# A change to a kernel

A Trainium2 kernel in raw Bass. Each change is traced through the code before it is run; then its result is given, and at the end why.

## The inputs

From the reference program:

~~~python
D_MODEL = 1024
BATCH = 1
SEQ = 512
DEPTH = 1
CHUNK = 64
Q_BLOCK = 128
MIX_WIDTH = D_MODEL
POOL_WIDTH = MIX_WIDTH // 2
POOL_WINDOWS = (2, 4, 8, 16)
POOL_GROUPS = len(POOL_WINDOWS)
POOL_GROUP_DIM = POOL_WIDTH // POOL_GROUPS
ATTN_WIDTH = MIX_WIDTH - POOL_WIDTH
DIFF_HEAD_DIM = 64
V_HEAD_DIM = 2 * DIFF_HEAD_DIM
N_DIFF_HEADS = ATTN_WIDTH // V_HEAD_DIM
IN_WIDTH = POOL_WIDTH + 3 * ATTN_WIDTH
D_FF = 2816
CONV_WIDTH = 3
ROPE_THETA = 10000.0
EPS = 1e-6
PLE_DIM = 256
ATT_HEADS = 8
ATT_HEAD_DIM = 64
KV_LATENT = 128
IDX_HEADS = 8
IDX_HEAD_DIM = 64
TOPK_MAX = 256
ATT_SCALE = ATT_HEAD_DIM ** -0.5
IDX_W_SCALE = (IDX_HEADS ** -0.5) * (IDX_HEAD_DIM ** -0.5)
REL_BUCKETS = 32
REL_MAX_DIST = 128
HG_HEADS = 4
HG_KEY_DIM = 128
HG_VAL_DIM = 128
ATT_WIDTH = ATT_HEADS * ATT_HEAD_DIM
IDX_Q_WIDTH = IDX_HEADS * IDX_HEAD_DIM
HG_KW = HG_HEADS * HG_KEY_DIM
HG_VW = HG_HEADS * HG_VAL_DIM
N_IN = sum(IN_SPLITS)
_drawn_inputs = setup_inputs
def setup_inputs(seed=0):
    out = dict(first_inputs(seed))
    for name, value in second_inputs(seed + 1).items():
        if name != "x":
            out[name + "_2"] = value
    return out
def setup_inputs(seed=0):
    import zlib
    import numpy as np
    out = dict(_drawn_inputs(seed))
    spreads = {}
    factors = {'lambda_k2': 6.949,
     'conv_b': 2.762,
     'rel_bias_2': 4.572,
     'kv_norm_g_2': 3.614,
     'kidx_norm_g_2': 3.128,
     'b_gate_2': 8.0,
     'ffn2_pre_g_2': 2.889,
     'ffn2_post_g_2': 4.305,
     'ple_pre_g_2': 18.262,
     'hgrn_lb_2': 3.087,
     'hgrn_norm_g_2': 4.877,
     'ple_post_g_2': 3.143}
    for name, (base, spread) in spreads.items():
        noise = np.random.default_rng([zlib.crc32(name.encode()), seed]).standard_normal(out[name].shape)
        drawn = base * np.exp(spread * noise) if base else spread * noise
        out[name] = __import__('jax').numpy.asarray(drawn.astype(out[name].dtype))
    for name, factor in factors.items():
        out[name] = (out[name] * factor).astype(out[name].dtype)
    return out
~~~

## The kernel

This version passes the check below. Parts that the changes do not touch are left out, as marked.

~~~python
from contextlib import ExitStack
import numpy as np
import concourse.bass as bass
from concourse import mybir
F32 = mybir.dt.float32
F32R = mybir.dt.float32r
BF16 = mybir.dt.bfloat16
I32 = mybir.dt.int32
ALU = mybir.AluOpType
ACT = mybir.ActivationFunctionType
AX_X = mybir.AxisListType.X
P = 128
T = 512
D = 1024
DC = D // P
FF = 2816
FC = FF // P
QB = T // P
EPS = 1e-6
HEADS = 4
DSA_HEADS = 8
DIFF_SCALE = 64 ** -0.5
# ... lines 23 to 38 left out
PARAMS = {}
# ... lines 40 to 46 left out
    PARAMS[_name] = (_at, _n)
    _at += _n
N_PARAMS = _at
# ... lines 50 to 59 left out
UNIT = {}
_at = 0
for _name, _n, _c in STAGES:
    UNIT[_name] = (_at, _n, _c)
# ... lines 64 to 67 left out
def spread(first_tile, end_tile, rates):
    steps, at, end = [], first_tile * DC, end_tile * DC
    for rate in rates:
        pieces, left = [], min(rate, end - at)
        while left:
            n = min(left, DC - at % DC)
            pieces.append((at // DC, at % DC, at % DC + n))
            at, left = at + n, left - n
        steps.append(pieces)
    assert at == end, (at, end)
    return steps
# ... lines 79 to 102 left out
_tiles("down1", 0, DC)
_tiles("up2", 0, AUX_BANKS, AUX_BANKS, BANKS)
_tiles("up2", AUX_BANKS, 2 * FC)
# ... lines 106 to 142 left out
IDX_STEPS = [(i, h) for i in (3, 2, 1) for h in range(DSA_HEADS)]
AFTER2 = {n: [] for n in range(len(TILES2))}
AFTER2[3].append(("stat", "ckv"))
AFTER2[4].append(("spread", "ckv"))
AFTER2[5] += [("stat", "kidx"), ("wturn", 0)]
AFTER2[6] += [("spread", "kidx"), ("ckvtok", 0)]
for _t in range(4):
    AFTER2[8 + _t] += [("qlat", 2 * _t), ("qlat", 2 * _t + 1)]
# ... lines 151 to 157 stand in the diff
            _aux(*_ev)
for _a in range(DSA_STEPS + 4):
    if _a < DSA_STEPS:
        _aux("logit", _a)
# ... lines 162 to 169 left out
STAT = {n: i for i, n in enumerate(
    ["norm1"] + [f"head{h}" for h in range(4)] + ["norm2", "final1", "pre1", "post1", "mixpre", "ckv", "kidx"]
    + [f"hgrn{h}" for h in range(4)] + ["postmix", "pre2", "post2", "plepre", "plepost"])}
SUM = {n: i for i, n in enumerate(n for n in (m.replace("head0", "head").replace("hgrn0", "hgrn") for m in STAT)
# ... lines 174 to 179 stand in the diff
                  ("pre2", 8), ("p", 2), ("plepre", 8)):
    SPLIT[_name] = _at
    _at += _n
def bucket(dist):
# ... lines 184 to 218 left out
def two_blocks(nc, ins, spill, bias_rows, out):
    with ExitStack() as ctx:
# ... lines 221 to 240 left out
        a_hi = keep("a_hi", [P, DC, T], F32R)
        y_at = keep.at[0]
        a_lo = keep("a_lo", [P, DC, T], F32R)
# ... lines 244 to 247 left out
        par = keep("par", [P, N_PARAMS])
        ident = keep("ident", [P, P])
        ones = keep("ones", [P, P])
        sum_sq = keep("sum_sq", [P, T])
        sq = keep("sq", [P, 2, T])
        chunk = keep("chunk", [P, 2, T])
        root = keep("root", [P, 4 * QB])
        inverse = keep("inverse", [P, 4 * QB])
        diagonal = keep("diagonal", [P, T])
        rstd = keep("rstd", [P, T])
        rstd_mix = keep("rstd_mix", [P, T])
        gate = keep("gate", [P, T])
        val = keep("val", [P, T])
        silu = keep("silu", [P, T])
        small = keep("small", [P, 64])
        lam_in = keep("lam_in", [P, 4, 64])
        y = placer(y_at, room_at)("y", [P, DC, T])
# ... lines 265 to 270 stand in the diff
        count = r1("count", [P, 4, PAD])
        cos = r1("cos", [P, T])
        sin = r1("sin", [P, T])
        q1 = r1("q1", [P, HEADS, T])
# ... lines 275 to 312 left out
        score = [tri] + [r2(f"score{i}", [P, (i + 1) * P]) for i in range(1, QB)]
# ... lines 314 to 345 left out
        bank = [ctx.enter_context(nc.psum_tensor(f"bank{i}", [P, T], F32)) for i in range(8)]
        stat_bank = bank[7]
# ... lines 348 to 353 left out
        def tile_read(stage, i):
            return tile_sem(stage, i), TILE[stage, i][1] + 1
# ... lines 356 to 363 left out
        def prm(name, i=0, rows=P):
            return par[0:rows, PARAMS[name][0] + i:PARAMS[name][0] + i + 1]
        def sem(name):
            return ctx.enter_context(nc.semaphore(name))
# ... lines 368 to 375 left out
        total_ready = sem("total_ready")
        root_ready = sem("root_ready")
        head_summed = sem("head_summed")
        diagonal_ready = sem("diagonal_ready")
        spread_ready = sem("spread_ready")
# ... lines 381 to 386 stand in the diff
        act_ready = sem("act_ready")
        x_ready = sem("x_ready")
        y_ready = sem("y_ready")
        x_loaded = [sem(f"x_loaded{k}") for k in range(DC)]
# ... lines 391 to 438 left out
        def _(sp):
            def load_unit(src, u, slot, size):
                sp.dma_start(raw[:, slot, 0:size], src).then_inc(raw_loaded[slot], 16)
            def load_stage(name):
                first, n, blocks = UNIT[name]
                src = ins["w_" + name]
# ... lines 445 to 483 left out
        def _(pool):
            def split_unit(u, size, it=0, per_loop=0):
                slot, half = u % SLOTS, u % SLOTS
                hi, lo, src = w_hi[:, half, 0:size], w_lo[:, half, 0:size], raw[:, slot, 0:size]
                pool.wait_ge(unit_high, u + 1 + it * per_loop)
                pool.tensor_tensor(lo, src, hi.bitcast(F32), ALU.subtract).then_inc(unit_split, 1)
# ... lines 490 to 502 left out
            def make_diff(e):
# ... lines 504 to 509 left out
                src = run[:, h % 2, max(0, l - 6), :].rearrange("p (n c) -> p n c", c=2 * b)
# ... lines 511 to 522 left out
            for a in range(DSA_STEPS + 4):
                if a < DSA_STEPS:
# ... lines 525 to 533 left out
                    pool.tensor_tensor(bias_mask[a % 2][:, 0:end], t_bias[:, h % 2, first_col:first_col + end],
                                       score[i][:, :], ALU.add).then_inc(bias_mask_ready, 1)
# ... lines 536 to 543 left out
        def _(pe):
            mm = nc.tensor.matmul
            def wait(pair):
                pe.wait_ge(pair[0], pair[1])
# ... lines 548 to 569 left out
            def fill(stage, pieces):
                for t, c0, c1 in pieces:
                    u, dst = UNIT[stage][0] + t, tile_bank(stage, t)
                    if c0 == 0:
                        wait_bank(stage, t)
                        pe.wait_ge(unit_split, u + 1)
                    for c in range(c0, c1):
                        cols = slice(c * P, (c + 1) * P)
                        wh, wl = w_hi[:, u % SLOTS, cols], w_lo[:, u % SLOTS, cols]
                        mm(dst[:, :], wh, a_hi[:, c, :], start=(c == 0), stop=False)
                        mm(dst[:, :], wh, a_lo[:, c, :], start=False, stop=False)
                        step = mm(dst[:, :], wl, a_hi[:, c, :], start=False, stop=(c == DC - 1))
                    if c1 == DC:
                        step.then_inc(unit_done, 1)
            def aux_wait(*name):
                n = AUX[name]
                if n >= AUX_BANKS:
                    pe.wait_ge(aux_free[n % AUX_BANKS], n // AUX_BANKS)
                return bank[BANKS + n % AUX_BANKS]
            def sum_columns(source, column=0):
                for j in range(QB):
                    step = mm(stat_bank[:, column + j:column + j + 1], source[:, j * P:(j + 1) * P], ones[:, 0:1],
                              start=True, stop=True)
                return step
            def stat_bank_free(name):
# ... lines 595 to 601 stand in the diff
                pe.wait_ge(head_sq, h + {"head": 1, "hgrn": 7}[group])
                if h == 0:
                    stat_bank_free(group + "0")
                sum_columns(sq[:, h % 2, :], QB * h).then_inc(total_ready if h == HEADS - 1 else head_summed, 1)
            def spread(name):
                pe.wait_ge(diagonal_ready, STAT[name] + 1)
                stat_bank_free(name)
                mm(stat_bank[:, :], ones[:, :], diagonal[:, :], start=True, stop=True).then_inc(spread_ready, 1)
            def total_x(name):
                sum_x(name)
                spread(name)
            def first_three(stage, split, hi=a_hi, lo=a_lo, spread_after=()):
                first = UNIT[stage][0]
                for i in range(3):
                    wait_bank(stage, i)
                pe.wait_ge(unit_split, first + 3)
                for k in range(DC):
                    pe.wait_ge(act_ready, SPLIT[split] + k + 1)
                    for i in range(3):
                        dst, cols = tile_bank(stage, i), slice(k * P, (k + 1) * P)
                        wh, wl = w_hi[:, (first + i) % SLOTS, cols], w_lo[:, (first + i) % SLOTS, cols]
                        mm(dst[:, :], wh, hi[:, k, :], start=(k == 0), stop=False)
                        mm(dst[:, :], wh, lo[:, k, :], start=False, stop=False)
                        step = mm(dst[:, :], wl, hi[:, k, :], start=False, stop=(k == DC - 1))
                        if k == DC - 1:
                            step.then_inc(unit_done, 1)
                    if spread_after and k == 0:
                        sum_head("head", HEADS - 1)
                    if k in spread_after:
                        spread(f"head{spread_after.index(k)}")
            def first_tiles(stage, split, summed=False):
                if summed:
                    sum_x(split)
                first_three(stage, split)
                if not summed:
                    sum_x(split)
# ... lines 638 to 648 stand in the diff
                        unit_blocks(first + j, blocks, tile_bank(stage, j), 0, a_hi, a_lo, True, True, it, 4)
            def down(stage, turn):
                first = UNIT[stage][0]
                with pe.Fori(0, DC // 4) as it:
                    for at, i in enumerate(DOWN_ORDER):
# ... lines 654 to 656 left out
                        if j == 0:
                            pe.wait_ge(hidden_ready, FC * turn + (half + 1) * DOWN_CHUNKS)
                        unit_blocks(first + at, DOWN_CHUNKS, tile_bank(stage, j),
                                    half * DOWN_CHUNKS, h_hi, h_lo, half == 0, half == 1, it, 8)
            def aux1(t):
                name = aux_of_tile1(t)
                dst = aux_wait(*name)
                wait(tile_read("proj1", t))
# ... lines 665 to 674 left out
            sum_x("norm1")
            for a in range(ATT_STEPS + 2):
                if a == 0:
                    fill("proj1", [(3, 0, 4)])
                    spread("norm1")
                    fill("proj1", [(3, 4, 7)])
                    for t in range(LEAD1):
                        aux1(t)
                if a < ATT_STEPS:
# ... lines 684 to 693 stand in the diff
                    fill("proj1", FILL1[a])
                    for t in AUX1[a]:
                        aux1(t)
                if 1 <= a <= ATT_STEPS:
                    dst = aux_wait("turn", a - 1)
# ... lines 699 to 703 left out
                if a < 2:
                    dst = aux_wait("bias", a)
# ... lines 706 to 723 left out
                if a == ATT_STEPS:
                    for g in range(len(WINDOWS)):
                        dst = aux_wait("pool", g)
                        pe.wait_ge(pool_ready, g + 1)
                        mm(dst[:, :], pool_w[:, g, :], pool_d[:, g, :], start=True, stop=True).then_inc(aux_ready, 1)
            first_three("wo", "mix1", spread_after=(1, 2, 3, 4))
            for i in range(3, DC):
# ... lines 731 to 737 stand in the diff
            pe.wait_ge(const2_loaded, 16 * 3)
            for i in range(AUX_BANKS):
                wait(tile_read("up2", i))
            for n in range(LEAD2):
                if n == 0:
                    first_tiles("proj2", "mixpre")
                if n > 3:
                    project("proj2", n)
                for kind, m in AFTER2[n]:
                    if kind == "stat":
                        pe.wait_ge(head_sq, 5 + (m == "kidx"))
                        stat_bank_free(m)
                        sum_columns(sq[:, int(m == "kidx"), :]).then_inc(total_ready, 1)
                    elif kind == "spread":
                        spread(m)
                    elif kind == "wturn":
                        dst = aux_wait(kind, m)
                        wait(tile_read("proj2", 2))
# ... lines 756 to 759 left out
                    elif kind == "ckvtok":
                        dst = aux_wait(kind, m)
# ... lines 762 to 765 left out
                    elif kind == "qlat":
                        dst = aux_wait(kind, m)
                        wait(tile_read("proj2", 7 + m // 2))
# ... lines 769 to 771 left out
                    elif kind == "vturn":
                        dst = aux_wait(kind, m)
                        wait(tile_read("proj2", 11 + m))
# ... lines 775 to 778 left out
                    else:
                        dst = aux_wait(kind, m)
                        i, h = IDX_STEPS[m]
                        pe.wait_ge(norm_ready, 2)
                        wait(tile_read("proj2", 3 + h // 2))
# ... lines 784 to 786 left out
            for a in range(DSA_STEPS + 4):
                if a < DSA_STEPS:
                    h, i = a // QB, a % QB
                    end = (i + 1) * P
                    dst = aux_wait("logit", a)
# ... lines 792 to 794 left out
                if 2 <= a < DSA_STEPS + 2:
                    b = a - 2
                    dst = aux_wait("turn2", b)
# ... lines 798 to 888 left out
            for i in range(DC):
# ... lines 890 to 892 left out
                if i == 0:
                    pe.wait_ge(act_ready, SPLIT["p"] + 2)
# ... lines 895 to 907 left out
        def _(act):
            fn = nc.scalar.activation
            def wait(pair):
                act.wait_ge(pair[0], pair[1])
            def unit_high_part(u, it=0, per_loop=0):
                if u >= LAST_UNIT:
                    return
                slot, size = u % SLOTS, BLOCKS_OF[u] * P
                act.wait_ge(raw_loaded[slot], 16 * (u // SLOTS + 1) + it * (16 * per_loop // SLOTS))
                fn(w_hi[:, slot, 0:size], raw[:, slot, 0:size], ACT.Copy).then_inc(unit_high, 1)
            def units_done(v, it=0, per_loop=0):
                act.wait_ge(unit_done, v + it * per_loop)
                if v + 2 not in EARLY:
                    unit_high_part(v + 2, it, per_loop)
            def tile_finished(stage, i):
                first = UNIT[stage][0]
                if not stage.startswith("down"):
                    units_done(first + i + 1)
                    return
                group = first + 8 * (i // 4)
                if i % 4 == 0:
                    for n in range(4):
                        units_done(group + n + 1)
                units_done(group + 5 + i % 4)
            def last_tile_finished(stage):
# ... lines 933 to 944 stand in the diff
                    root_ready, 1)
            def square_head(group, h, src):
                if h >= 2:
                    act.wait_ge(head_summed, h - 1 + (3 if group == "hgrn" else 0))
                fn(sq[:, h % 2, :], src[:, h, :], ACT.Square).then_inc(head_sq, 1)
            def high(c, dst):
                act.wait_ge(chunk_ready, c + 1)
                fn(dst, chunk[:, c % 2, :], ACT.Copy).then_inc(hi_ready, 1)
            def scaled_high(g, k):
                fn(a_hi[:, k, :], x[:, k, :], ACT.Copy, scale=prm(g, k)).then_inc(hi_ready, 1)
            def scaled_highs(stage, g, before, units):
                for k in range(DC):
                    act.wait_ge(x_ready, before + k + 1)
                    scaled_high(g, k)
                    square(stage, k, x[:, k, :], (x_ready, before + k + 1))
                    if k == 3:
                        unit_high_part(UNIT[units][0] + 3)
                take_root(stage, D)
                for n in range(2):
                    units_done(UNIT[units][0] + n + 1)
# ... lines 965 to 967 left out
            def keep_branch(stage, square_stage):
                for k in range(DC):
# ... lines 970 to 974 left out
                    fn(y[:, k, :], tile_bank(stage, k)[:, :], ACT.Copy).then_inc(tile_sem(stage, k), 1)
            for dst, name in ((rot[:, :], "c_rot"), (pool_w[:, :, :], "pool_w"), (count[:, :, :], "c_count"),
                              (onehot[:, :], "c_onehot"), (rel[:, :], "rel")):
                src = ins[name].rearrange("p (g c) -> p g c", g=4) if name == "c_count" else ins[name]
                act.dma_start(dst, src).then_inc(const1_loaded, 16)
# ... lines 980 to 998 left out
            def keep_tile1(t):
# ... lines 1000 to 1006 left out
                fn(unrot[:, r % 2, :], tile_bank("proj1", t)[:, :], ACT.Copy).then_inc(tile_sem("proj1", t), 1)
# ... lines 1008 to 1015 left out
            for a in range(ATT_STEPS + 2):
                if a < ATT_STEPS:
# ... lines 1018 to 1023 left out
                    for n in range(2):
                        act.wait_ge(neg_max, 2 * a + n + 1)
                        s = 2 * (a % 2) + n
                        fn(prob[:, a % 2, n, 0:end], aux_bank("score", a, n)[:, 0:end], ACT.Exp,
                           bias=small[:, 8 + s:9 + s], scale=DIFF_SCALE,
                           accum_out=small[:, 12 + s:13 + s]).then_inc(aux_sem("score", a, n), 1)
# ... lines 1030 to 1034 left out
                if 1 <= a <= ATT_STEPS:
                    act.wait_ge(aux_ready, AUX["turn", a - 1] + 1)
                    n = ((a - 1) % QB + 1) * P
                    fn(attn_t[:, (a - 1) % 2, 0:n], aux_bank("turn", a - 1)[:, 0:n], ACT.Copy).then_inc(
                        aux_sem("turn", a - 1), 1)
                if a < 2:
                    act.wait_ge(aux_ready, AUX["bias", a] + 1)
                    cols = slice(0, T) if a == 0 else slice(T, BIAS_COLS)
                    fn(bias_slot[:, cols], aux_bank("bias", a)[0:DSA_HEADS, 0:cols.stop - cols.start],
                       ACT.Copy).then_inc(aux_sem("bias", a), 1)
                if a == 1:
                    wait(aux_read("bias", 0))
                    wait(aux_read("bias", 1))
                    act.dma_start(bias_rows, bias_slot[:, :].rearrange("h (o c) -> h o c", o=1).broadcast_to(
                        [DSA_HEADS, P, BIAS_COLS])).then_inc(bias_out, 16)
                if a >= 2 and (a - 2) % QB == QB - 1:
                    h = (a - 2) // QB
                    act.wait_ge(head_ready, h + 1)
                    fn(o1[:, h, :], tile_bank("attn", h)[:, :], ACT.Copy).then_inc(tile_sem("attn", h), 1)
                    wait(tile_read("attn", h))
                    if h == 0:
                        act.wait_ge(sum_added, DC)
# ... lines 1057 to 1072 left out
            def silu_pairs(i, it=0, per_loop=0):
                first = UNIT["up1"][0]
                for j in (i, i + 1):
                    units_done(first + 2 * j + 1, it, 2 * per_loop)
                    units_done(first + 2 * j + 2, it, 2 * per_loop)
# ... lines 1078 to 1080 left out
            with act.Fori(0, FC // 2 - 2) as it:
                silu_pairs(2, it, 2)
            silu_pairs(FC - 2)
            for k in range(DC):
                if k == DC - 1:
# ... lines 1086 to 1094 stand in the diff
                def one(i, it=0, per_loop=0):
                    if i:
                        units_done(first + 2 * i + 1, it, 2 * per_loop)
                    act.wait_ge(tile_sem(stage, 2 * i), TILE[stage, 2 * i][1] + 1 + it * (2 * per_loop // BANKS))
                    fn(slots[i % 2][:, :], slots[i % 2][:, :], ACT.Silu).then_inc(silu_ready, 1)
                    if i:
                        units_done(first + 2 * i + 2, it, 2 * per_loop)
# ... lines 1102 to 1114 left out
            def load_bias(h):
                src = bias_rows[h]
# ... lines 1117 to 1124 left out
            fn(small[:, 36:40], small[:, 32:36], ACT.Sigmoid).then_inc(lam_exp, 1)
            def keep_gate(n):
# ... lines 1127 to 1129 left out
                fn(spill_slot[s % 2][:, :], tile_bank("proj2", n)[:, :], ACT.Copy).then_inc(tile_sem("proj2", n), 1)
                wait(tile_read("proj2", n))
                act.dma_start(spill[s], spill_slot[s % 2][:, :]).then_inc(spill_out[s % 2], 16)
            for n, name in enumerate(TILES2[:LEAD2]):
# ... lines 1134 to 1139 left out
                if kind in ("ckv", "kidx"):
                    wait(tile_read("proj2", n))
                    fn(sq[:, n, :], (ckv_raw, kidx_raw)[n][:, :], ACT.Square).then_inc(head_sq, 1)
                elif kind in SPILLED:
                    s = SPILLED[kind] + t
                    wait(tile_read("proj2", n))
# ... lines 1146 to 1170 left out
            for a in range(DSA_STEPS + 4):
# ... lines 1172 to 1177 left out
                if a < DSA_STEPS:
# ... lines 1179 to 1183 left out
                    fn(prob2[:, a % 2, 0:end], logit[:, a % 2, 0:end], ACT.Exp,
                       bias=small[:, 24 + a % 2:25 + a % 2],
# ... lines 1186 to 1221 left out
            for h in range(HEADS):
                for l, b in enumerate(LEVELS):
# ... lines 1224 to 1242 left out
                    if l >= 8:
                        for m in (7, 8):
# ... lines 1245 to 1247 left out
                            src = aux_bank("pair", h, m)
# ... lines 1249 to 1318 left out
        def _(dve):
            v = nc.vector
            steps = [0]
            def step(ins_, it=0, per_loop=0):
                steps[0] += 1
                ins_.then_inc(dve_step, 1)
                dve.wait_ge(dve_step, steps[0] + (it * per_loop if per_loop else 0))
            def wait(pair):
                dve.wait_ge(pair[0], pair[1])
            def invert(name, columns=QB):
                dve.wait_ge(root_ready, SUM[name] + 1)
                step(v.reciprocal(inverse[:, 0:columns], root[:, 0:columns]))
            def make_diagonal(column=0):
                v.tensor_tensor(diagonal[:, :].rearrange("p (j t) -> p j t", j=QB),
                                ident[:, :].rearrange("p (o t) -> p o t", o=1).broadcast_to([P, QB, P]),
                                inverse[:, column:column + QB].rearrange("p (j o) -> p j o", o=1).broadcast_to(
                                    [P, QB, P]), ALU.mult).then_inc(diagonal_ready, 1)
            def take_rstd(name, dst=rstd):
                n = STAT[name]
                dve.wait_ge(spread_ready, n + 1)
                v.tensor_copy(dst[:, :], stat_bank[:, :]).then_inc(rstd_ready, 1)
                dve.wait_ge(rstd_ready, n + 1)
            def norm_heads(group, src, g, before):
                invert(group, HEADS * QB)
                make_diagonal()
                for h in range(HEADS):
# ... lines 1345 to 1351 left out
                    if h:
                        dve.wait_ge(chunk_ready, c)
                    v.scalar_tensor_tensor(chunk[:, c % 2, :], src[:, h, :], g(h), rstd[:, :], ALU.mult,
                                           ALU.mult).then_inc(chunk_ready, 1)
                    made(c)
                low(before + HEADS - 1, a_lo[:, 3 + HEADS, :], a_hi[:, 3 + HEADS, :])
            def rsqrt(name):
                invert(name)
                make_diagonal()
                take_rstd(name)
            def low(c, dst, hi):
                dve.wait_ge(hi_ready, c + 1)
                v.tensor_tensor(dst, chunk[:, c % 2, :], hi.bitcast(F32), ALU.subtract).then_inc(act_ready, 1)
            def made(c):
                dve.wait_ge(chunk_ready, c + 1)
            def slot_free(c):
                if c >= 2:
                    dve.wait_ge(act_ready, c - 1)
            def split_unit(u, it=0, per_loop=0):
                slot, size = u % SLOTS, BLOCKS_OF[u] * P
                dve.wait_ge(unit_high, u + 1 + it * per_loop)
                v.tensor_tensor(w_lo[:, slot, 0:size], raw[:, slot, 0:size], w_hi[:, slot, 0:size].bitcast(F32),
                                ALU.subtract).then_inc(unit_split, 1)
            def scaled_low(stage, g, k):
                dve.wait_ge(hi_ready, SPLIT[stage] + k + 1)
                v.scalar_tensor_tensor(a_lo[:, k, :], x[:, k, :], prm(g, k), a_hi[:, k, :].bitcast(F32), ALU.mult,
                                       ALU.subtract).then_inc(act_ready, 1)
            def scaled_done(stage, units):
                dve.sem_inc(chunk_ready, DC)
                split_unit(UNIT[units][0] + 3)
                invert(stage)
                make_diagonal()
                if units.startswith("up"):
                    split_unit(UNIT[units][0] + 4)
                take_rstd(stage)
            def norm_to_split(name, stage, g):
                rsqrt(name)
                c0 = SPLIT[stage]
                for k in range(DC + 1):
                    if k < DC:
                        slot_free(c0 + k)
                        v.scalar_tensor_tensor(chunk[:, (c0 + k) % 2, :], x[:, k, :], prm(g, k), rstd[:, :],
                                               ALU.mult, ALU.mult).then_inc(chunk_ready, 1)
                    if k:
# ... lines 1396 to 1408 stand in the diff
                        split_unit(UNIT[stage][0] + 2 * k + n)
            def splits_after(stage, k):
                u = UNIT[stage][0]
                if stage.startswith("down"):
                    if k < DC - 2:
                        split_unit(u + 8 * (k // 4) + 7 + k % 4)
                elif 0 < k < DC - 1:
                    split_unit(u + k + 3)
            def late_splits(stage, k):
                u = UNIT[stage][0]
                if stage.startswith("down") and k == DC - 2:
                    split_unit(u + 2 * DC + 1)
# ... lines 1421 to 1434 stand in the diff
                for k in range(DC + 1):
                    if k < DC:
                        if last_read is not None:
                            wait(last_read(k))
                        if k >= 2:
                            dve.wait_ge(signal, before + k - 1)
                        step(v.scalar_tensor_tensor(chunk[:, k % 2, :], src[:, k, :], prm(g, k), rstd[:, :],
                                                    ALU.mult, ALU.mult))
                        v.tensor_tensor(x[:, k, :], x[:, k, :], chunk[:, k % 2, :], ALU.add).then_inc(signal, 1)
                    if k and square_stage:
                        add_square(square_stage, k - 1)
                    if k and split:
                        scaled_low(split[0], split[1], k - 1)
                        add_square(split[0], k - 1)
# ... lines 1449 to 1451 left out
            v.memset(neg_row[:, 64:P], 0.0)
            step(v.memset(one_row[:, :], 1.0))
            dve.wait_ge(par_loaded, 16)
            for k in range(DC):
# ... lines 1456 to 1461 stand in the diff
            dve.wait_ge(const1_loaded, 16 * 7)
            step(v.tensor_copy(angle[:, :], pos_i[:, :]))
            step(v.tensor_scalar(angle[:, :], angle[:, :], prm("inv_freq"), None, ALU.mult))
            step(v.tensor_scalar(turns[:, :], angle[:, :], float(1 / (2 * np.pi)), ROUND, ALU.mult, ALU.add))
            step(v.tensor_scalar(turns[:, :], turns[:, :], ROUND, None, ALU.subtract))
            for part in TURN_PARTS:
                step(v.scalar_tensor_tensor(angle[:, :], turns[:, :], -part, angle[:, :], ALU.mult, ALU.add))
            v.tensor_scalar(sin[:, :], angle[:, :], PI_BELOW, -PI_BELOW, ALU.min, ALU.max).then_inc(trig_in, 1)
            step(v.scalar_tensor_tensor(cos[:, :], angle[:, :], -1.0, angle[:, :], ALU.mult, ALU.max))
            v.tensor_scalar(cos[:, :], cos[:, :], -1.0, float(np.pi / 2), ALU.mult, ALU.add).then_inc(trig_in, 1)
            step(v.tensor_tensor(lam_in[:, 0:3:2, :], lam_in[:, 0:3:2, :], lam_in[:, 1:4:2, :], ALU.mult))
            v.tensor_reduce(small[:, 1:3], lam_in[:, 0:3:2, :], AX_X, ALU.add).then_inc(lam_sum, 1)
            lb = PARAMS["hgrn_lb0"][0]
            v.tensor_tensor(small[:, 32:36], par[:, lb:lb + 4], par[:, lb + 4:lb + 8], ALU.subtract).then_inc(
# ... lines 1476 to 1479 left out
            v.tensor_tensor(cos[:, :], cos[:, :], rstd[:, :], ALU.mult).then_inc(cos_scaled, 1)
            v.tensor_tensor(sin[:, :], sin[:, :], rstd[:, :], ALU.mult).then_inc(cos_scaled, 1)
            dve.wait_ge(cos_scaled, 2)
            def take_tile1(t):
# ... lines 1484 to 1493 left out
                v.tensor_tensor(dst, tile_bank("proj1", t)[:, :], rstd[:, :], ALU.mult).then_inc(
                    tile_sem("proj1", t), 1)
            def rotate(t):
# ... lines 1497 to 1499 left out
                wait(tile_read("proj1", t))
# ... lines 1501 to 1507 left out
                v.tensor_tensor(dst, dst, rope_a[:, :], ALU.add).then_inc(rope_done, 1)
                dve.wait_ge(rope_done, r + 1)
            def pool_difference(t):
                g = TILES1[t][1]
                w = WINDOWS[g]
                wait(tile_read("proj1", t))
                token = pool_in[:, g % 2, PAD:]
                src, shift, n = pool_in[:, g % 2, :], 1, 0
                while shift < w:
                    to = pool_s[:, n % 2, :]
                    step(v.tensor_tensor(to[:, PAD:], src[:, PAD:], src[:, PAD - shift:PAD + T - shift], ALU.add))
                    src, shift, n = to, 2 * shift, n + 1
# ... lines 1520 to 1522 left out
                v.tensor_tensor(diff_[:, 0:w], rope_a[:, 0:w], token[:, 0:w], ALU.subtract).then_inc(pool_ready, 1)
# ... lines 1524 to 1536 left out
                        step(v.tensor_reduce(small[:, 6:7], aux_bank("score", a, n)[:, 0:end], AX_X, ALU.max))
# ... lines 1538 to 1565 left out
            for g in range(4):
# ... lines 1567 to 1571 left out
                dve.sem_inc(aux_sem("pool", g), 1)
                dve.sem_inc(chunk_ready, 1)
# ... lines 1574 to 1586 left out
            def conv_pairs(turn, it=0, skip=0):
# ... lines 1588 to 1590 left out
                for j in range(2):
                    for n, dst in ((0, gate), (1, val)):
# ... lines 1593 to 1595 left out
                        v.tensor_tensor(b[:, :], tile_bank("up1", tile)[:, :], rstd[:, :], ALU.mult).then_inc(
# ... lines 1597 to 1606 left out
                        if n == 0:
                            dve.sem_inc(gate_ready, 1)
# ... lines 1609 to 1611 left out
                    v.tensor_scalar(hidden_at(h_hi, it, at), val[:, :], 1.0, None, ALU.mult).then_inc(high_done, 1)
                    dve.wait_ge(high_done, it * 2 + (at + 1))
                    v.tensor_tensor(hidden_at(h_lo, it, at), val[:, :], hidden_at(h_hi, it, at).bitcast(F32),
                                    ALU.subtract).then_inc(hidden_ready, 1)
                    dve.wait_ge(hidden_ready, it * 2 + (at + 1))
            conv_pairs(0, skip=2)
            at_loop = steps[0]
            with dve.Fori(0, FC // 2 - 2) as it:
                conv_pairs(1, it)
# ... lines 1621 to 1640 stand in the diff
                        n = FC * turn + 2 * at + j + 1
                        dve.wait_ge(unit_done, u0 + 2 * j + 1 + it * 4)
                        v.tensor_tensor(slots[j][:, :], bank[g][:, :], rstd[:, :], ALU.mult).then_inc(bank_free[g], 1)
                        if 2 * j >= skip:
                            split_unit(u0 + 2 * j + 3, it, 4)
                        dve.wait_ge(unit_done, u0 + 2 * j + 2 + it * 4)
                        v.tensor_tensor(val[:, :], bank[u][:, :], rstd[:, :], ALU.mult).then_inc(bank_free[u], 1)
                        dve.wait_ge(bank_free[u], u_uses + 1 + it)
                        dve.wait_ge(silu_ready, n + it * 2)
                        step(v.tensor_tensor(val[:, :], slots[j][:, :], val[:, :], ALU.mult), it, 2)
                        v.tensor_scalar(hidden_at(h_hi, it, 2 * at + j), val[:, :], 1.0, None, ALU.mult).then_inc(
                            high_done, 1)
                        dve.wait_ge(high_done, n + it * 2)
                        v.tensor_tensor(hidden_at(h_lo, it, 2 * at + j), val[:, :],
                                        hidden_at(h_hi, it, 2 * at + j).bitcast(F32), ALU.subtract).then_inc(
                            hidden_ready, 1)
# ... lines 1657 to 1667 stand in the diff
                    wait(tile_done(stage, k))
                    splits_after(stage, k)
                    add_square(square_stage, k)
                    late_splits(stage, k)
            hiddens("up2", 1)
            branch_kept("down2", "post1")
            add_branch("post1", "ffn1_post_g", y, lambda k: tile_read("down2", k), x_ready, DC,
                       split=("mixpre", "mix_pre_g"))
            dve.sem_inc(chunk_ready, DC)
# ... lines 1677 to 1680 left out
            def take_tile2(n):
# ... lines 1682 to 1700 left out
                v.tensor_tensor(dst, tile_bank("proj2", n)[:, :], rstd_mix[:, :], ALU.mult).then_inc(
                    tile_sem("proj2", n), 1)
            def norm_keys(name):
                n, src, dst, g = {"ckv": (0, ckv_raw, ckv, "kv_norm_g"),
                                  "kidx": (1, kidx_raw, kidx, "kidx_norm_g")}[name]
                rsqrt(name)
                wait(tile_read("proj2", n))
                v.scalar_tensor_tensor(dst[:, :], src[:, :], prm(g), rstd[:, :], ALU.mult, ALU.mult).then_inc(
# ... lines 1709 to 1713 left out
            def selected(i):
                v.tensor_scalar(score[i][:, :], score[i][:, :], -2e38, NEG, ALU.is_gt, ALU.mult).then_inc(
                    selected_ready, 1)
                dve.wait_ge(selected_ready, QB - i)
            def index_step(s):
                i, h = IDX_STEPS[s]
                w = (i + 1) * P
                wait(aux_read("idx", s))
# ... lines 1722 to 1724 left out
                else:
                    v.scalar_tensor_tensor(score[i][:, :], relu[:, s % 2, 0:w], widx[:, i, h:h + 1],
                                           score[i][:, :], ALU.mult, ALU.add).then_inc(relu_used, 1)
# ... lines 1728 to 1891 left out
            add_branch("postmix", "mix_post_g", y, lambda k: tile_read("out", k), x_ready, 2 * DC,
                       split=("pre2", "ffn2_pre_g"))
# ... lines 1894 to 1905 left out
            add_branch("post2", "ffn2_post_g", y, lambda k: tile_read("down3", k), x_ready, 3 * DC,
                       split=("plepre", "ple_pre_g"))
# ... lines 1908 to 1936 left out
def _layout(i):
    w2 = i["w_in_2"][0]
    at = {}
# ... lines 1940 to 1942 left out
        at[name] = pos
# ... lines 1944 to 1973 left out
    par = {
# ... lines 1975 to 1999 left out
def kernel(**inputs):
# ... lines 2001 to 2004 left out
    ins = {name: nc.dram_tensor(f"in_{name}", a.shape, mybir.dt.from_np(a.dtype), kind="ExternalInput").ap()
           for name, a in arrays.items()}
    spill = nc.dram_tensor("spill", (28, P, T), F32, kind="Internal").ap()
    bias_rows = nc.dram_tensor("bias_rows", (DSA_HEADS, P, BIAS_COLS), F32, kind="Internal").ap()
# ... lines 2009 to 2012 left out
~~~

## The check

Each version is built for the chip and then run in the instruction-level simulator with its race detector on. The run must end, and the outputs must be finite and agree with the reference within bounds. A version can fail by a data race, a semaphore race, a deadlock, NaN or inf, wrong values, a read of memory that it has not written, or a refusal by the build. The simulator fills memory that was never written with NaN and refuses most reads of bytes that still belong to an earlier tile.

## Change 1, to the kernel above

~~~diff
--- before.py
+++ after.py
@@ -151,7 +151,7 @@
     AFTER2[12 + _t].append(("vturn", _t))
 _room = TILES2.index("gate0") - 1 - 7
 for _s in range(len(IDX_STEPS)):
-    AFTER2[7 + _s * _room // (len(IDX_STEPS) - 1)].append(("idx", _s))
+    AFTER2[7 + _s // 2 * _room // (len(IDX_STEPS) // 2 - 1)].append(("idx", _s))
 for _n in AFTER2:
     for _ev in AFTER2[_n]:
         if _ev[0] not in ("stat", "spread"):
@@ -174,6 +174,10 @@
                                   if n.rstrip("123") == n or n.rstrip("123") not in ("head", "hgrn"))}
 SQUARE = {n: 8 * i for i, n in enumerate(
     ["norm1", "norm2", "final1", "pre1", "post1", "mixpre", "postmix", "pre2", "post2", "plepre", "plepost"])}
+def square_at(stage, k):
+    if stage in ("final1", "pre1"):
+        return SQUARE["final1"] + 2 * k + (stage == "pre1")
+    return SQUARE[stage] + k
 SPLIT = {}
 _at = 0
 for _name, _n in (("norm1", 8), ("mix1", 8), ("norm2", 8), ("pre1", 8), ("mixpre", 8), ("y", 8), ("merged", 8),
@@ -265,6 +269,9 @@
         spill_slot = [gate, val]
         logf = silu
         bias_mask = [sum_sq, diagonal]
+        sums = {"pre1": val}
+        both_g = small[:, 48:56]
+        folded = small[:, 56:60]
         r1 = placer(room_at, room_end)
         rot = r1("rot", [P, P])
         pool_w = r1("pool_w", [P, 4, P])
@@ -381,6 +388,7 @@
         rstd_ready = sem("rstd_ready")
         sq_ready = sem("sq_ready")
         sum_added = sem("sum_added")
+        folded_ready = sem("folded_ready")
         head_sq = sem("head_sq")
         chunk_ready = sem("chunk_ready")
         hi_ready = sem("hi_ready")
@@ -595,7 +603,7 @@
                 if STAT[name]:
                     pe.wait_ge(rstd_ready, STAT[name])
             def sum_x(name):
-                pe.wait_ge(sum_added, SQUARE[name] + DC)
+                pe.wait_ge(sum_added, square_at(name, DC - 1) + 1)
                 stat_bank_free(name)
                 sum_columns(sum_sq).then_inc(total_ready, 1)
             def sum_head(group, h):
@@ -638,11 +646,23 @@
                 fill(stage, [(3, 0, 4)])
                 spread(split)
                 fill(stage, [(3, 4, DC)])
+            def folded_tiles(stage):
+                first_three(stage, "pre1")
+                sum_x("final1")
+                pe.wait_ge(sum_added, square_at("pre1", DC - 1) + 1)
+                sum_columns(sums["pre1"], QB).then_inc(total_ready, 1)
+                fill(stage, [(3, 0, 3)])
+                spread("final1")
+                fill(stage, [(3, 3, DC)])
+                spread("pre1")
             def hidden(stage, split, aux_before, summed=False):
                 first, n, blocks = UNIT[stage]
                 for b in range(AUX_BANKS):
                     pe.wait_ge(aux_free[b], (aux_before - b + AUX_BANKS - 1) // AUX_BANKS)
-                first_tiles(stage, split, summed)
+                if split == "pre1":
+                    folded_tiles(stage)
+                else:
+                    first_tiles(stage, split, summed)
                 with pe.Fori(0, n // 4 - 1) as it:
                     for j in range(4, 8):
                         wait_bank(stage, j, it)
@@ -684,10 +704,11 @@
                     h, i = a // QB, a % QB
                     end = (i + 1) * P
                     pe.wait_ge(rope_done, 2 * h + 2)
-                    for n in range(2):
-                        dst = aux_wait("score", a, n)
+                    scores = [aux_wait("score", a, n) for n in range(2)]
+                    for n, dst in enumerate(scores):
                         rows = slice(64 * n, 64 * n + 64)
                         mm(dst[:, 0:end], q1[rows, h, i * P:end], k1[rows, h, 0:end], start=True, stop=False)
+                    for dst in scores:
                         mm(dst[:, end - 64:end], neg_row[0:1, :], one_row[0:1, :], start=False,
                            stop=True).then_inc(aux_ready, 1)
                 if 0 < a < ATT_STEPS:
@@ -731,7 +752,6 @@
                 project("wo", i)
             hidden("up1", "norm2", AUX["pool", len(WINDOWS) - 1] + 1, summed=True)
             down("down1", 0)
-            total_x("final1")
             hidden("up2", "pre1", AUX["pool", len(WINDOWS) - 1] + 1)
             down("down2", 1)
             total_x("post1")
@@ -933,12 +953,12 @@
                 v = UNIT[stage][0] + UNIT[stage][1]
                 unit_high_part(v + 2)
                 act.wait_ge(unit_done, v)
-            def square(stage, k, src, made):
-                q = SQUARE[stage] + k
+            def square(stage, k, src, made, scale=1.0):
+                q = square_at(stage, k)
                 wait(made)
                 if q >= 2:
                     act.wait_ge(sum_added, q - 1)
-                fn(sq[:, q % 2, :], src, ACT.Square).then_inc(sq_ready, 1)
+                fn(sq[:, q % 2, :], src, ACT.Square, scale=scale).then_inc(sq_ready, 1)
             def take_root(name, width, columns=QB):
                 act.wait_ge(total_ready, SUM[name] + 1)
                 fn(root[:, 0:columns], stat_bank[:, 0:columns], ACT.Sqrt, bias=prm("eps"), scale=1.0 / width).then_inc(
@@ -1086,9 +1106,16 @@
                     last_tile_finished("down1")
                 else:
                     tile_finished("down1", k)
+                wait(tile_read("down1", k))
+                fn(a_hi[:, k, :], x[:, k, :], ACT.Copy, scale=both_g[:, k:k + 1]).then_inc(hi_ready, 1)
                 square("final1", k, x[:, k, :], tile_read("down1", k))
+                square("pre1", k, x[:, k, :], tile_read("down1", k), prm("norm_final_g", k))
+            unit_high_part(UNIT["up2"][0] + 3)
             take_root("final1", D)
-            scaled_highs("pre1", "ffn1_pre_g", 0, "up2")
+            act.wait_ge(folded_ready, 1)
+            fn(root[:, 0:QB], folded, ACT.Sqrt, bias=prm("eps"), scale=1.0 / D).then_inc(root_ready, 1)
+            for n in range(2):
+                units_done(UNIT["up2"][0] + n + 1)
             def silus(stage, turn):
                 first = UNIT[stage][0]
                 slots = [gate, silu]
@@ -1396,13 +1423,14 @@
                         made(c0 + k - 1)
                         low(c0 + k - 1, a_lo[:, k - 1, :], a_hi[:, k - 1, :])
             def add_square(stage, k):
-                q = SQUARE[stage] + k
+                q = square_at(stage, k)
+                total = sums[stage] if stage in sums else sum_sq
                 dve.wait_ge(sq_ready, q + 1)
                 if k == 0:
-                    v.tensor_copy(sum_sq[:, :], sq[:, q % 2, :]).then_inc(sum_added, 1)
+                    v.tensor_copy(total[:, :], sq[:, q % 2, :]).then_inc(sum_added, 1)
                 else:
                     dve.wait_ge(sum_added, q)
-                    v.tensor_tensor(sum_sq[:, :], sum_sq[:, :], sq[:, q % 2, :], ALU.add).then_inc(sum_added, 1)
+                    v.tensor_tensor(total[:, :], total[:, :], sq[:, q % 2, :], ALU.add).then_inc(sum_added, 1)
             def splits_before(stage, k):
                 if stage.startswith("down") and k % 4 == 0:
                     for n in range(3, 7):
@@ -1421,14 +1449,21 @@
                     split_unit(u + 2 * DC + 2)
                 if not stage.startswith("down") and k == DC - 1:
                     split_unit(u + DC + 2)
-            def add_tiles(stage, square_stage):
+            def add_tiles(stage, square_stage, folded_to=None):
                 for k in range(DC):
                     splits_before(stage, k)
                     wait(tile_done(stage, k))
                     v.tensor_tensor(x[:, k, :], x[:, k, :], tile_bank(stage, k)[:, :], ALU.add).then_inc(
                         tile_sem(stage, k), 1)
                     splits_after(stage, k)
+                    if folded_to:
+                        dve.wait_ge(hi_ready, SPLIT[folded_to] + k + 1)
+                        v.scalar_tensor_tensor(a_lo[:, k, :], x[:, k, :], both_g[:, k:k + 1],
+                                               a_hi[:, k, :].bitcast(F32), ALU.mult, ALU.subtract).then_inc(
+                            act_ready, 1)
                     add_square(square_stage, k)
+                    if folded_to:
+                        add_square(folded_to, k)
                     late_splits(stage, k)
             def add_branch(name, g, src, last_read, signal, before, square_stage=None, split=None):
                 rsqrt(name)
@@ -1456,6 +1491,8 @@
                 scaled_low("norm1", "norm_mix_g", k)
                 add_square("norm1", k)
             dve.sem_inc(chunk_ready, DC)
+            final, pre = PARAMS["norm_final_g"][0], PARAMS["ffn1_pre_g"][0]
+            step(v.tensor_tensor(both_g, par[:, final:final + DC], par[:, pre:pre + DC], ALU.mult))
             for name, factor in (("attn_norm_g", 1.0 - LAM_INIT), ("ffn1_post_g", 0.5), ("ffn2_post_g", 0.5)):
                 first, n = PARAMS[name]
                 step(v.tensor_scalar(par[:, first:first + n], par[:, first:first + n], factor, None, ALU.mult))
@@ -1621,20 +1658,30 @@
             assert steps[0] - at_loop == per
             steps[0] += per * (FC // 2 - 3)
             conv_pairs(FC // 2 - 1)
-            add_tiles("down1", "final1")
-            rsqrt("final1")
-            for k in range(DC + 1):
-                if k < DC:
-                    v.scalar_tensor_tensor(x[:, k, :], x[:, k, :], prm("norm_final_g", k), rstd[:, :], ALU.mult,
-                                           ALU.mult).then_inc(x_ready, 1)
-                if k:
-                    scaled_low("pre1", "ffn1_pre_g", k - 1)
-                    add_square("pre1", k - 1)
-            scaled_done("pre1", "up2")
+            add_tiles("down1", "final1", "pre1")
+            dve.sem_inc(chunk_ready, DC)
+            split_unit(UNIT["up2"][0] + 3)
+            invert("final1")
+            pre_sum = stat_bank[:, QB:2 * QB]
+            dve.wait_ge(total_ready, SUM["pre1"] + 1)
+            step(v.tensor_tensor(folded, pre_sum, inverse[:, 0:QB], ALU.mult))
+            v.tensor_tensor(folded, folded, inverse[:, 0:QB], ALU.mult).then_inc(folded_ready, 1)
+            dve.wait_ge(folded_ready, 1)
+            make_diagonal()
+            take_rstd("final1", rstd_mix)
+            dve.wait_ge(root_ready, SUM["pre1"] + 1)
+            step(v.reciprocal(inverse[:, QB:2 * QB], root[:, 0:QB]))
+            step(v.tensor_tensor(inverse[:, QB:2 * QB], inverse[:, QB:2 * QB], inverse[:, 0:QB], ALU.mult))
+            make_diagonal(QB)
+            split_unit(UNIT["up2"][0] + 4)
+            take_rstd("pre1")
+            def finish_norm(k):
+                v.scalar_tensor_tensor(x[:, k, :], x[:, k, :], prm("norm_final_g", k), rstd_mix[:, :], ALU.mult,
+                                       ALU.mult).then_inc(x_ready, 1)
             def hiddens(stage, turn):
                 first = UNIT[stage][0]
                 slots = [gate, silu]
-                def pairs(at, it=0, skip=0):
+                def pairs(at, it=0, skip=0, finish=()):
                     u0 = first + 4 * at
                     for j in range(2):
                         (g, g_uses), (u, u_uses) = TILE[stage, 4 * at + 2 * j], TILE[stage, 4 * at + 2 * j + 1]
@@ -1657,11 +1704,18 @@
                         dve.wait_ge(hidden_ready, n + it * 2)
                         if 2 * j + 1 >= skip:
                             split_unit(u0 + 2 * j + 4, it, 4)
-                pairs(0, skip=2)
-                with dve.Fori(0, FC // 2 - 2) as it:
-                    pairs(1, it)
-                steps[0] += 2 * (FC // 2 - 3)
+                        for k in finish[j:j + 1]:
+                            finish_norm(2 * k)
+                            finish_norm(2 * k + 1)
+                lead = 2 if stage == "up2" else 1
+                for at in range(lead):
+                    pairs(at, skip=2 * (at == 0), finish=(2 * at, 2 * at + 1) if stage == "up2" else ())
+                with dve.Fori(0, FC // 2 - 1 - lead) as it:
+                    pairs(lead, it)
+                steps[0] += 2 * (FC // 2 - 2 - lead)
                 pairs(FC // 2 - 1)
+                if stage == "up2":
+                    dve.wait_ge(x_ready, DC)
             def branch_kept(stage, square_stage):
                 for k in range(DC):
                     splits_before(stage, k)
~~~

### Trace

1. Hunks in order:
- `idx` events move to pairs per tile slot.
- `square_at` interleaves final1 and pre1 squares.
- New names: `sums = {"pre1": val}`, `both_g` (small 48:56), `folded` (small 56:60) and semaphore `folded_ready`.
- `sum_x` uses `square_at`.
- PE gets `folded_tiles`: two column sums into `stat_bank`, then two spreads.
- Score matmuls are regrouped over two aux banks. `total_x("final1")` is removed.
- ACT `square` gains a scale. In the down1 loop ACT makes `a_hi` and two squares per k, then two roots.
- DVE `add_square` takes a total, `add_tiles` also makes `a_lo`, and `both_g` is computed.
- The final1/pre1 block is rewritten. `finish_norm` moves into `pairs`, whose lead becomes 2 for up2.

2. idx placement. There are 24 steps, so `_s // 2` runs 0..11 and the divisor is 11. Steps 0,1 land at slot 7 and steps 22,23 at 7+_room, the same ends as before. `("spread","kidx")` sits at slot 6, before any idx. The query tiles are 3..6, all projected by slot 7. Aux numbers come from the same list. The DVE and ACT consumers of that list are partly left out; the printed lines show no cycle.

3. Scores. Both `aux_wait` calls come first, then `start=True` into two banks, then the closing masks. Consecutive aux numbers fall on different banks, so neither start clears the other's bits. The second wait needs only an older use to be released, not score 0 of this step. Each `aux_ready` increment is still in order 0, 1.

4. Square counters. SQUARE["final1"]=16, so final1 k takes q=16+2k and pre1 k takes 17+2k. For k=0 these are 16 and 17; for k=3, 22 and 23; for k=7, 30 and 31. The next stage, post1, starts at 32. ACT waits `sum_added >= q-1` before overwriting `sq[q % 2]`, which is the add of q-2. DVE waits `sq_ready >= q+1` and, for k above 0, `sum_added >= q`. ACT order (final, pre) matches DVE order (final, pre). PE waits 31 for final1 and 32 for pre1. These agree.

5. Does `val` still have a user? conv_pairs on DVE waited for its last `hidden_ready`, so its reads of `val` are complete before the k=0 copy. The next write of `val` is in `pairs(0)`, after `take_rstd("pre1")`. That waits for a spread PE issues after its read of `val`; matmuls complete in order. Closed.

6. Down1 loop, k=0, 4, 7. DVE adds the bank into x and increments tile_sem. ACT waits `tile_read`, writes `a_hi`, increments `hi_ready` to SPLIT["pre1"]+k+1, then squares twice. DVE waits `hi_ready`, writes `a_lo`, increments `act_ready`, then performs both adds. The eight increments of each match the eight removed with `scaled_highs` and `scaled_low`; `sem_inc(chunk_ready, DC)` remains. PE's last reads of `a_hi` were in up1, and down1 uses `h_hi`. `both_g` is written after `par_loaded`, under `step`, before this use. Other printed `small` columns stop at 40.

7. Algebra. The pre sum is sum((x*gf)^2); multiplied twice by r it gives the squared sum of the normalised x. Sqrt with 1/D and eps, then reciprocal times r, gives the combined scale for x*gf*gp. The scale of Square applies before squaring. The values agree with the old path.

8. Weight units. ACT makes high up2+3 after the loop, and DVE splits it before `invert("final1")`, which PE's fill of tile 3 needs. High up2+4 follows from `units_done` of up2+2, after both roots. DVE splits it before `take_rstd("pre1")`. PE finished units 0..2 in `first_three`, so no cycle forms. SPLIT["pre1"]+8 does not depend on PE's later work.

9. Roots and diagonals. `invert("final1")` waits `root_ready`, hence ACT's first read of the statistics bank is over before DVE reads `pre_sum`. ACT's second write of `root` waits `folded_ready`, after the first reciprocal. The second diagonal follows `take_rstd("final1", rstd_mix)`, so PE has read the first. Both spreads wait for the preceding `rstd_ready` value. `folded` is in SBUF; `pre_sum` is the only PSUM input of its instruction, so that is legal for VectorE.

10. What lies between the two column sums? PE:
`sum_x("final1")` writes bank 7 columns 0..3 and increments `total_ready` to SUM["final1"]+1.
Then `pe.wait_ge(sum_added, square_at("pre1", DC - 1) + 1)`, that is 32.
Then `sum_columns(sums["pre1"], QB)` writes bank 7 columns 4..7.
ACT's `take_root("final1", D)` waits only `total_ready >= SUM["final1"]+1` and reads `stat_bank[:, 0:4]`. Can the wait for 32 hold PE behind that read? `sum_added` is incremented by DVE adds, not by the ACT root. Those adds follow the k=7 `act_ready` closely, while PE still has k=7's nine matmuls to run, so 32 is usually reached early. Nothing on PE waits `root_ready`.

11. The bytes are disjoint, but the bank and all four quadrants are shared. The Trainium skill's PSUM page says a TensorE write and a ScalarE read on the same bank and quadrant at once raise a collision even at disjoint columns, and bad data may be read. Compare the grouped heads: only h=3 increments `total_ready`, the other three increment `head_summed`, so ACT never reads the bank while head sums are written. Here the first sum already releases ACT. The four matmuls of the second sum stand right behind it, unordered with the Sqrt. The pair stays open.

12. The later DVE read of `pre_sum` waits SUM["pre1"]+1, after the second sum. PE then fills other banks, and its spread into bank 7 waits for a diagonal made after that read. Those pairs are closed.

13. `pairs`. For up2 lead=2: at=0 finishes k=0,1 and 2,3; at=1 finishes 4,5 and 6,7, eight `x_ready` increments. The loop runs 11-1-2=8 trips covering at=2..9, then at=10. Steps add 2*(11-2-2)=14, two per trip for seven further trips. With lead=1: 9 trips, 16 added. `finish_norm` writes x after ACT's squares and `a_hi` copies were waited on, and `x_ready >= 8` precedes the next reader.

14. Weighing: counters, data flow, slots and algebra close. The one open pair is the PE write of bank 7 columns 4..7 against ACT's root read of columns 0..3. No semaphore orders it, and the instructions are adjacent in time. It depends on whether the detector judges by bank; if only by byte, the version would pass. The forecast is a PSUM bank conflict.

Verdict before the run: it fails with a data race (chance of passing: 40 in 100).

### Result

The version failed with a data race.

~~~text
PsumBankConflict: PSUM bank conflict (core 0): Activation READ(bank7) and the earlier PE WRITE(bank7) both use PSUM bank 7, partitions 0-31, and nothing orders them: the earlier instruction is PE instruction #2444 and engine Activation is only synchronized with PE instructions through #2440.
Prior Instruction I-2749 :  PE Matmult out=[dt.float32@bank7_set+7:[[512, 128], [1, 1]]] in=[dt.float32@ones_59_set:[[128, 128], [1, 1]], dt.float32@val_69_set+384:[[512, 128], [1, 128]]] start_tensor_calc=True stop_tensor_calc=True tile_size=(128, 128) tile_position=(0, 0)  update:S[total_ready]++1
Current Instruction I-7098 : ACT Activation wait:S[total_ready]>=4 out=[dt.float32@root_63_set:[[16, 128], [1, 4]]] in=[dt.float32@bank7_set:[[512, 128], [1, 4]], dt.float32@par_57_set+300:[[301, 128], [1, 1]], 0.0009765625, 0] func=ActivationFunctionType.Sqrt  update:S[root_ready]++1
~~~

## Trying a fix

Steps 10 and 11 found this fault. The earlier write, PE instruction #2444, is the last matmul over `val` into column 7; ACT's Sqrt waits `total_ready` >= 4, which covers PE only through #2440. The root must wait for `SUM["pre1"] + 1`, which is 5.

~~~diff
--- before.py
+++ after.py
@@ -1112,4 +1112,5 @@
                 square("pre1", k, x[:, k, :], tile_read("down1", k), prm("norm_final_g", k))
             unit_high_part(UNIT["up2"][0] + 3)
+            act.wait_ge(total_ready, SUM["pre1"] + 1)
             take_root("final1", D)
             act.wait_ge(folded_ready, 1)
~~~

The wait for 5 puts all eight column matmuls before the Sqrt. PE reaches that increment through `sum_added` >= 32, which needs the squares and adds but no root, so no cycle forms. The later spread already follows both readers through the diagonal. The remaining risk is a fault that this early stop hid, likely in the unit order, the reuse of `val`, or left-out uses of `small` columns 48 to 59. Chance of passing: 80 in 100.

The patched version passed the check.

The run confirms that ordering the root behind the second sum clears the conflict, and that no fault hidden by the early stop shows in the simulator; the patched version was not run on a chip. The patch cures the fault and keeps every part of the change. It gives up the possible overlap of the first root with the second column sum. The try's "must" is too strong: a PE wait for the first root's `root_ready` before the second sum would also order the pair; that was not run. The forecast's remark on `small` guessed at left-out lines.

## Why change 1 failed

The rule goes by bank and 32-partition quadrant, not by byte: the message applies it, and the Trainium skill's PSUM page states it. Before the change, one sum preceded each root outside the head groups, and the head groups withheld `total_ready` until the last head.

A chip is exposed too: the page measured a TensorE write against a ScalarE read as `PSUM_COLLISION` even at disjoint columns. Whether this pair overlaps there is not run.

The trace in hindsight. The forecast was right, by the right cause. Steps 10 and 11 decided it, and both hold. The result settles step 14's doubt whether the detector judges by bank or by byte: by bank and partitions. The patched version passes, which agrees in the simulator with the closings of steps 4 to 9, 12 and 13. Steps 2, 3 and 6 leaned partly on left-out lines, for aux numbering, consumers of the `idx` list and other uses of `small`.

To carry over. When a change adds a PE write to a PSUM bank that another engine reads, check every write to the same bank and 32-partition quadrant, not just to the columns read. Each must be ordered with the read: the reader's wait covers the write, or the write waits for the read to finish.
